# A change to a kernel

A Trainium2 kernel in raw Bass. Each change is traced through the code before it is run; then its result is given, and at the end why.

## The inputs

From the reference program:

~~~python
D_MODEL = 1024
BATCH = 1
SEQ = 512
DEPTH = 1
GDN_HEADS = 8
GDN_DK = 128
GDN_DV = 128
SSD_HEADS = 16
SSD_HEADDIM = 64
SSD_GROUPS = 2
SSD_STATE = 128
CONV_K = 4
CHUNK = 64
D_FF = 2816
FFN_CONV_K = 3
EPS = 1e-6
GDN_QK = GDN_HEADS * GDN_DK
GDN_V = GDN_HEADS * GDN_DV
SSD_D = SSD_HEADS * SSD_HEADDIM
SSD_BC = SSD_GROUPS * SSD_STATE
SSD_HPG = SSD_HEADS // SSD_GROUPS
MIX_WIDTH = GDN_V + SSD_D
GDN_CONV_CH = 2 * GDN_QK + GDN_V
SSD_CONV_CH = SSD_D + 2 * SSD_BC
IN_SPLITS = (GDN_QK, GDN_QK, GDN_V, GDN_V, GDN_HEADS, GDN_HEADS,
             SSD_D, SSD_D, SSD_BC, SSD_BC, SSD_HEADS)
D_IN_PROJ = sum(IN_SPLITS)
DEPTH_2 = 2
Q_BLOCK = 128
NORM_EPS = 1e-6
SB_HEADS = 8
SB_HEAD_DIM = 64
SB_WIDTH = SB_HEADS * SB_HEAD_DIM
POOL_WINDOWS = (2, 4, 8, 16)
POOL_GROUPS = len(POOL_WINDOWS)
POOL_WIDTH = D_MODEL - SB_WIDTH
POOL_GROUP_DIM = POOL_WIDTH // POOL_GROUPS
EVEN_IN_WIDTH = 3 * SB_WIDTH + POOL_WIDTH
EVEN_MIX_WIDTH = SB_WIDTH + POOL_WIDTH
GLA_HEADS = 4
def setup_inputs(seed=0):
    out = dict(first_inputs(seed))
    for name, value in second_inputs(seed + 1).items():
        if name != "x":
            out[name + "_2"] = value
    return out
def setup_inputs(seed=0):
    import zlib
    import numpy as np
    out = dict(_drawn_inputs(seed))
    spreads = {}
    factors = {'ffn_conv_b': 2.775,
     'mix_norm_even_2': 5.283,
     'sb_q_gain_2': 8.0,
     'sb_k_gain_2': 8.0,
     'mix_norm_odd_2': 4.386,
     'gla_b_a_2': 26.933,
     'gla_o_gain_2': 23.639,
     'ffn_norm_2': 4.37,
     'ffn_conv_b_2': 8.0}
    for name, (base, spread) in spreads.items():
        noise = np.random.default_rng([zlib.crc32(name.encode()), seed]).standard_normal(out[name].shape)
        drawn = base * np.exp(spread * noise) if base else spread * noise
        out[name] = __import__('jax').numpy.asarray(drawn.astype(out[name].dtype))
    for name, factor in factors.items():
        out[name] = (out[name] * factor).astype(out[name].dtype)
    return out
~~~

## The kernel

This version passes the check below. Parts that the changes do not touch are left out, as marked.

~~~python
from contextlib import ExitStack
import numpy as np
import concourse.bass as bass
from concourse import mybir
F32 = mybir.dt.float32
F32R = mybir.dt.float32r
ALU = mybir.AluOpType
ACT = mybir.ActivationFunctionType
P = 128
S = 512
D = 1024
KD = D // P
F = 2816
KF = F // P
HALF = KF // 2
TILE = 4 * S
RAW = 4
SPLIT = 2
EPS = 1e-6
def at(base, i, per):
    return base if i is None else base + per * i
class Columns:
    def __init__(self):
        self.start, self.n = {}, 0
    def add(self, name, n):
# ... lines 26 to 36 left out
def program(nc, x_in, w8, w11, par_in, cst_in, small_in, out, plan):
    cols = columns()
    ctx = ExitStack()
    with ctx:
# ... lines 41 to 45 left out
        X = fixed("X", [P, KD * S])
        base_h = top[0]
        HH = fixed("HH", [P, KD * S], F32R)
        HL = fixed("HL", [P, KD * S], F32R)
        Y = nc.alloc_sbuf_tensor_at("Y", [P, KD * S], F32, offset=base_h)
        raw = [fixed(f"raw{j}", [P, HALF * P]) for j in range(RAW)]
        whi = [fixed(f"whi{j}", [P, HALF * P], F32R) for j in range(SPLIT)]
        wlo = [fixed(f"wlo{j}", [P, HALF * P], F32R) for j in range(SPLIT)]
# ... lines 54 to 57 left out
        FREE = top[0]
        TMP = nc.sbuf_usable_end // 32 * 32 - 6 * TILE
        def place(name, n, offset, dt=F32):
            assert offset >= FREE and offset + 4 * n <= nc.sbuf_usable_end, name
            return nc.alloc_sbuf_tensor_at(name, [P, n], dt, offset=offset)
# ... lines 63 to 70 left out
        def tile(t, k):
            return t[:, k * S:(k + 1) * S]
        def dtile(t, k):
            return t[:, bass.ds(k * S, S)]
        sq = [place(f"sq{j}", S, TMP + j * TILE) for j in range(2)]
        hn = [place(f"hn{j}", S, TMP + (2 + j) * TILE) for j in range(2)]
        ln = place("ln", S, TMP + 4 * TILE)
        rs = place("rs", S, TMP + 5 * TILE)
        squares = place("squares", KD * S, FREE + 24 * TILE)
        taps = [place(f"taps{j}", S, TMP + j * TILE) for j in range(4)]
# ... lines 81 to 86 stand in the diff
        sems = {}
        def sem(name):
            if name not in sems:
                sems[name] = ctx.enter_context(nc.semaphore(name))
            return sems[name]
        params_in, small_loaded, x_loaded = sem("params_in"), sem("small_loaded"), [sem(f"x_loaded{j}") for j in range(KD // 2)]
        raw_in = [sem(f"raw_in{j}") for j in range(RAW)]
        w_hi_ready, w_lo_ready = sem("w_hi_ready"), sem("w_lo_ready")
        unit_done = sem("unit_done")
        acc_read = sem("acc_read")
        sq_ready, sq_summed, rms_ready = sem("sq_ready"), sem("sq_summed"), sem("rms_ready")
        sq_added = sem("sq_added")
        hn_ready, hh_ready, h_ready = sem("hn_ready"), sem("hh_ready"), sem("h_ready")
        tap_ready, conv_step = sem("tap_ready"), sem("conv_step")
        silu_ready, prod_ready, fh_ready, f_ready = (sem(n) for n in ("silu_ready", "prod_ready", "fh_ready", "f_ready"))
        scaled = sem("scaled")
        x_ready = sem("x_ready")
# ... lines 104 to 107 left out
        def load_units(sp, src, n0, u0, count):
            kt = src.shape[2] // P
            def group(n0, u0, size, i):
                for j in range(size):
                    u, unit = u0 + j, n0 + j if i is None else i * RAW + (n0 + j)
                    if u >= RAW:
                        sp.wait_ge(w_lo_ready, at(u - RAW + 1, i, RAW))
                    sp.dma_start(raw[u % RAW][:, 0:kt * P],
                                 src[bass.ds(unit, 1), :, :].rearrange("a p c -> p (a c)")
                                 ).then_inc(raw_in[u % RAW], 16)
            head = count % RAW + (RAW if u0 == 0 else 0)
# ... lines 119 to 140 stand in the diff
                    pe.wait_ge(ready[0], ready[1] + k + 1)
                wh, wl = whi[w][:, k * P:(k + 1) * P], wlo[w][:, k * P:(k + 1) * P]
                nc.tensor.matmul(a[:, :], wh, tile(hi, k), start=start and k == 0, stop=False)
                nc.tensor.matmul(a[:, :], wh, tile(lo, k), start=False, stop=False)
                last = nc.tensor.matmul(a[:, :], wl, tile(hi, k), start=False, stop=stop and k == kt - 1)
            if part in (None, 3):
                last.then_inc(unit_done, 1)
        def sums_act(act, c, src, made, n):
            for k in range(n):
                act.wait_ge(*made(k))
                if k >= 2:
                    act.wait_ge(sq_summed, c["ssum"] + k - 1)
                nc.scalar.activation(sq[k % 2][:, :], tile(src, k), ACT.Square).then_inc(sq_ready, 1)
        def rms_act(act, summed, r, width):
            act.wait_ge(sq_summed, summed)
            nc.scalar.activation(ln[:, :], ss[:, :], ACT.Ln, scale=1.0 / width, bias=col("eps")).then_inc(ln_ready, 1)
# ... lines 157 to 172 left out
        def scaled_dve(dve, c, src, gain, used, u0):
            dve.wait_ge(rms_ready, c["rms"] + 1)
            for k in range(KD):
                if k >= 2:
                    dve.wait_ge(used, u0 + k - 1)
                last = nc.vector.scalar_tensor_tensor(out=hn[k % 2][:, :], in0=tile(src, k),
                                                      scalar=col(gain[0], gain[1] + k), in1=rs[:, :],
                                                      op0=ALU.mult, op1=ALU.mult).then_inc(hn_ready, 1)
        POOLED = 4
        def later_act(act, c, gain, made):
            for k in range(KD):
                act.wait_ge(*made(k))
                nc.scalar.activation(tile(HH, k), tile(X, k), ACT.Copy, scale=col(gain[0], gain[1] + k)).then_inc(hh_ready, 1)
                nc.scalar.activation(tile(squares, k), tile(X, k), ACT.Square).then_inc(sq_ready, 1)
            rms_act(act, c["ssum"] + KD - POOLED + 1, c["rms"], D)
        def later_low(dve, c, gain, k):
            dve.wait_ge(hh_ready, c["hh"] + k + 1)
            nc.vector.scalar_tensor_tensor(out=tile(HL, k), in0=tile(X, k), scalar=col(gain[0], gain[1] + k),
                                           in1=tile(HH, k).bitcast(F32), op0=ALU.mult,
                                           op1=ALU.subtract).then_inc(h_ready, 1)
        def later_pool(pool, c):
            for k in range(1, POOLED):
                pool.wait_ge(sq_ready, c["sq"] + k + 1)
# ... lines 196 to 212 stand in the diff
                pool.wait_ge(hh_ready, c["hh"] + k + 1)
                nc.gpsimd.tensor_tensor(tile(HL, k), hn[k % 2][:, :], tile(HH, k).bitcast(F32),
                                        ALU.subtract).then_inc(h_ready, 1)
        def post_act(act, c, later, gain, made):
            rms_act(act, c["ssum"], c["rms"], D)
# ... lines 218 to 240 stand in the diff
            def body(g, i):
                def n(base, per):
                    return at(base + per * g, i, per)
# ... lines 244 to 257 stand in the diff
                        act.wait_ge(prod_ready, n(p0 + j // 2 + 1, 2))
# ... lines 259 to 265 stand in the diff
                def n(base, per):
# ... lines 267 to 284 stand in the diff
                def n(base, per):
                    return at(base + per * g, i, per)
                for b in range(2):
                    pool.wait_ge(silu_ready, n(p0 + b + 1, 2))
                    pool.wait_ge(acc_read, n(t0 + 2 * b + 2, 4))
                    nc.gpsimd.tensor_tensor(taps[2 * b][:, :], taps[2 * b][:, :], taps[2 * b + 1][:, :],
                                            ALU.mult).then_inc(prod_ready, 1)
                    pool.wait_ge(fh_ready, n(p0 + b + 1, 2))
# ... lines 293 to 308 stand in the diff
            def sum_square(k, i=None):
                pe.wait_ge(sq_ready, at(c["sq"] + k + 1, i, 2))
                nc.tensor.matmul(ss[:, :], ones, sq[k % 2][:, :], start=k == 0, stop=k == KD - 1).then_inc(sq_summed, 1)
            def body(g, i):
                for j in range(4):
                    h = j % units
                    multiply(pe, u0 + 4 * g + j, t0 + per * g + j // units, i, 4, per, kt,
                             hi[h] if isinstance(hi, tuple) else hi[:, h * kt * S:(h + 1) * kt * S],
                             lo[h] if isinstance(lo, tuple) else lo[:, h * kt * S:(h + 1) * kt * S],
                             start=h == 0, stop=h == units - 1,
                             ready=(ready[0], ready[1] + h * kt) if g == 0 and j < units else None)
                    if first and g == 0 and j == 0:
                        first()
                    if square and h == 0 and 2 * g + j // 2:
                        sum_square(2 * g + j // 2 - 1, i)
            groups(pe, 2 * units, body)
            if square:
                sum_square(KD - 1)
        def back_act(act, c, kt, units, kt_next, y=None):
            log_exp(act)
# ... lines 329 to 344 stand in the diff
            def body(g, i):
                for j in range(4):
                    if (j + 1) % units == 0:
                        t, k = c["t"] + per * g + j // units, at(per * g + j // units, i, per)
                        x, y = (tile if i is None else dtile)(X, k), dst and (tile if i is None else dtile)(dst, k)
                        dve.wait_ge(unit_done, at(c["u"] + 4 * g + j + 1, i, 4))
                        if dst:
                            nc.vector.tensor_copy(y, acc[t % 2][:, :]).then_inc(acc_read, 1)
# ... lines 353 to 360 stand in the diff
        def scratch(name, tiles):
            t = place(name, tiles * S, off[0])
            off[0] += tiles * TILE
# ... lines 364 to 368 left out
        gla_decay = place("gla_decay", GH * GC, FREE + 43 * TILE)
# ... lines 370 to 372 left out
        gla_sq = [place(f"gla_sq{j}", S, FREE + j * TILE) for j in range(2)]
        gla_rs = [place(f"gla_rs{j}", S, FREE + (2 + j) * TILE) for j in range(4)]
        K0, V0, Q0, R0 = 1, 1 + GH, 1 + 3 * GH, 1 + 4 * GH
# ... lines 376 to 379 left out
        g_sq, g_sum, g_ln, g_rs, g_on = (sem("gla_" + n) for n in ("sq_ready", "sum_done", "ln_ready", "rs_ready", "o_normed"))
        def gla_act(act, c):
# ... lines 382 to 390 stand in the diff
                act.wait_ge(g_ln, h + 1)
                nc.scalar.activation(gla_rs[h][:, :], gla_rs[h][:, :], ACT.Exp, scale=-0.5).then_inc(g_rs, 1)
            def gates(h):
                act.wait_ge(g_diff, h + 1)
                nc.scalar.activation(gla_exp[h % 2][:, :], gla_exp[h % 2][:, :], ACT.Exp,
                                     scale=1 / 16).then_inc(g_exp, 1)
                nc.scalar.activation(gla_decay[:, h * GC:(h + 1) * GC], gla_cum[:, CH - 1:S:CH], ACT.Exp,
                                     scale=1 / 16).then_inc(g_exp, 1)
            log_exp(act)
            read(0, gla_low[0:16, :], rows=16)
            for h in range(GH):
# ... lines 402 to 405 left out
                nc.scalar.activation(gla_abs[:, :], bank[h % 2][:, :], ACT.Abs, bias=col("gla_b", h)).then_inc(g_abs, 1)
# ... lines 407 to 425 left out
            for j in range(2 * GH):
                if j >= 2:
                    act.wait_ge(g_sum, j - 1)
                nc.scalar.activation(gla_sq[j % 2][:, :], tile(gla_o, j), ACT.Square).then_inc(g_sq, 1)
# ... lines 430 to 433 left out
        def gla_o_act(act, n):
            act.wait_ge(g_odone, n + 1)
            nc.scalar.activation(gla_o[:, :].rearrange("p (j t) -> p j t", t=S)[:, :, n * CH:(n + 1) * CH],
                                 bank[4 + n % 2][:, :].rearrange("p (j t) -> p j t", t=CH), ACT.Copy).then_inc(g_ocopied, 1)
        def split_high(act, c):
            for k in range(KD):
                act.wait_ge(hn_ready, c["hn"] + k + 1)
                nc.scalar.activation(tile(HH, k), hn[k % 2][:, :], ACT.Copy).then_inc(hh_ready, 1)
        def gla_dve(dve, c):
# ... lines 443 to 449 stand in the diff
                nc.vector.tensor_tensor(tile(gla_kf, h), tile(gla_kf, h), gla_exp[h % 2][:, :], ALU.mult).then_inc(g_kdec, 1)
            lo(0)
            dve.wait_ge(g_reset, 2)
            for h in range(GH):
                lo(K0 + h)
                b = bank[h % 2]
                dve.wait_ge(g_abs, h + 1)
                nc.vector.tensor_scalar(gla_min[:, :], b[:, :], col("gla_b", h), 0.0, ALU.add, ALU.min).then_inc(g_step, 1)
                dve.wait_ge(g_soft, 2 * h + 2)
                dve.wait_ge(g_step, 3 * h + 1)
                nc.vector.tensor_tensor(gla_min[:, :], gla_min[:, :], gla_abs[:, :], ALU.subtract).then_inc(g_step, 1)
# ... lines 461 to 498 left out
            for k in range(KD):
# ... lines 500 to 505 left out
                nc.vector.tensor_tensor(hn[k % 2][:, :], tile(gla_o, k), tile(gla_r, k), ALU.mult).then_inc(hn_ready, 1)
# ... lines 507 to 510 left out
        def gla_pool(pool, c):
            pool.wait_ge(acc_read, c["t"] + 1)
# ... lines 513 to 516 left out
        def turn(pe, out, src):
            for k in range(4):
                last = nc.tensor.transpose(out[:, k * P:(k + 1) * P], src[:, k * P:(k + 1) * P], ident)
# ... lines 520 to 527 stand in the diff
                    pe.wait_ge(g_ocopied, n - 1)
                for j in range(2 * GH):
                    last = nc.tensor.matmul(bank[4 + n % 2][:, j * CH:(j + 1) * CH],
# ... lines 531 to 546 stand in the diff
                    pe.wait_ge(g_vcopied, j - 1)
                turn(pe, bank[4 + j % 2], tile(gla_vf, j % 2)).then_inc(g_vturned, 1)
            for j in range(2 * GH):
# ... lines 550 to 555 stand in the diff
                    turn_v(2 * GH - 1)
                pe.wait_ge(g_kdec, h + 1)
                if h >= 2:
                    pe.wait_ge(g_kcopied, h - 1)
                turn(pe, bank[2 + h % 2], tile(gla_kf, h)).then_inc(g_kturned, 1)
            for n in range(GC):
                mult(R0 + n)
                pe.wait_ge(g_kcopied, GH)
                pe.wait_ge(g_vcopied, 2 * GH)
                if n >= 2:
                    pe.wait_ge(g_state, 4 * (n - 1))
                lo = CH * (n % 2)
# ... lines 568 to 582 left out
        MH = place("MH", KD * S, off[0], F32R)
# ... lines 584 to 587 left out
        sb_vf, sb_pooled = sb_w, sb_sp
        b_vturned, b_vcopied, b_win, b_count, b_pooled, b_pool = (sem("sb_" + n) for n in (
            "v_turned", "v_copied", "window_step", "counted", "pooled", "pool_projected"))
        b_sq, b_sum, b_ln, b_rs, b_n = (sem("sb_" + n) for n in ("sq_ready", "sum_done", "ln_ready", "rs_ready", "qk_normed"))
# ... lines 592 to 594 left out
        sb_qgain = place("sb_qgain", 1, TMP - 32)
        sb_rs, sb_ln = scratch("sb_rs", 1), scratch("sb_ln", 1)
        def span(kb):
# ... lines 598 to 608 stand in the diff
            def read_qk(m):
                if m >= 2:
                    act.wait_ge(b_n, m - 1)
                if m == 0:
                    act.wait_ge(b_win, 20)
                read(8 + m, tile(sb_raw, m % 2))
                act.wait_ge(acc_read, t0 + 8 + m + 1)
                if m:
                    act.wait_ge(b_sum, m)
                nc.scalar.activation(sq[0][:, :], tile(sb_raw, m % 2), ACT.Square).then_inc(b_sq, 1)
            def rms_qk(m):
                act.wait_ge(b_sum, m + 1)
                if m:
                    act.wait_ge(b_n, m)
                nc.scalar.activation(sb_ln[:, :], bank[5][:, :], ACT.Ln, scale=1 / HD, bias=col("eps")).then_inc(b_ln, 1)
                act.wait_ge(b_ln, m + 1)
# ... lines 625 to 633 stand in the diff
            read_qk(0)
            rms_qk(0)
            high(0)
# ... lines 637 to 641 left out
            for h in range(2 * NP):
                for kb in (3, 2, 1, 0):
# ... lines 644 to 650 left out
                    nc.scalar.activation(a, a, ACT.Ln, bias=1.0).then_inc(b_soft, 1)
# ... lines 652 to 661 left out
                    high(4 + h // 2 - 1)
            high(7)
        def sb_dve(dve, c):
# ... lines 665 to 671 stand in the diff
                                      bank[j % 2][:, :].rearrange("p (c v) -> p c v", c=4)).then_inc(b_vcopied, 1)
            def to_hn(k, wait, src, scalar):
                dve.wait_ge(*wait)
                if k >= 2:
                    dve.wait_ge(h_ready, c["h"] + k - 1)
                nc.vector.tensor_scalar(hn[k % 2][:, :], src, scalar, None, ALU.mult).then_inc(hn_ready, 1)
            def pooled(g):
# ... lines 679 to 684 left out
                nc.vector.scalar_tensor_tensor(out=tile(sb_pooled, g % 2), in0=win, scalar=1.0 / w, in1=tile(sb_xb, g),
                                               op0=ALU.mult, op1=ALU.subtract).then_inc(b_pooled, 1)
            def normed(m):
                dve.wait_ge(b_rs, m + 1)
                dst = tile((sb_qn, sb_kn)[m % 2], m // 2 % 2)
                if m >= 4:
                    dve.wait_ge(b_arg, 8 * (m // 2 - 1))
# ... lines 692 to 700 stand in the diff
                if j:
                    pooled(j - 1)
                if j >= 2:
                    to_hn(j - 2, (b_pool, j - 1), bank[2 + j % 2][:, :], col("pool_scale", j - 2))
            dve.wait_ge(b_gain, 1)
            lo(8)
# ... lines 707 to 725 left out
        def sb_pool(pool, c):
            step = 0
            for g in range(4):
                src, win = tile(sb_xb, g), tile(sb_win, g % 2)
                pool.wait_ge(acc_read, c["t"] + 4 + g + 1)
                for d in range(g + 1):
# ... lines 732 to 737 left out
                    nc.gpsimd.tensor_tensor(dst[:, sh:S], src[:, sh:S], src[:, 0:S - sh], ALU.add).then_inc(b_win, 1)
                    src, step = dst, step + 2
            for k in range(KD):
                pool.wait_ge(hh_ready, c["hh"] + k + 1)
                nc.gpsimd.tensor_tensor(tile(ML, k), hn[k % 2][:, :], tile(MH, k).bitcast(F32),
# ... lines 743 to 750 stand in the diff
                if g >= 2:
                    pe.wait_ge(hn_ready, c["hn"] + g - 1)
                nc.tensor.matmul(bank[2 + g % 2][:, :], small[:, S + g * P:S + (g + 1) * P], tile(sb_pooled, g % 2),
                                 start=True, stop=True).then_inc(b_pool, 1)
            def sum_qk(m):
# ... lines 756 to 758 left out
                nc.tensor.matmul(bank[5][:, :], halves, sq[0][:, :], start=True, stop=True).then_inc(b_sum, 1)
            def scores(h):
# ... lines 761 to 763 left out
                if h == 0:
                    pe.wait_ge(hn_ready, c["hn"] + 4)
# ... lines 766 to 783 left out
            def values(h):
                r = slice(HD * (h % 2), HD * (h % 2) + HD)
                pe.wait_ge(b_w, 4 * h + 4)
                if h and h % 2 == 0:
                    pe.wait_ge(hn_ready, c["hn"] + 4 + h // 2)
# ... lines 789 to 792 left out
            def turn_v(j):
                pe.wait_ge(acc_read, t0 + j + 1)
# ... lines 795 to 809 stand in the diff
            mult(8)
            project_pool(2)
# ... lines 812 to 882 left out
        def sums_exp_act(act):
# ... lines 884 to 886 left out
            for table, sign in ((t_sum, 1.0), (t_negsum, -1.0)):
                nc.scalar.activation(table[:, :].rearrange("p (c n) -> p c n", c=NC), sums, ACT.Copy,
                                     scale=sign).then_inc(a_steps, 1)
# ... lines 890 to 931 left out
        def slot_act(act, s, j):
            act.wait_ge(unit_done, at(s.u + j + 1, s.i, 4))
            split_hi(act, s.u + j + 2, s.i, 4, KD)
            if j < s.taps:
# ... lines 936 to 938 left out
                nc.scalar.activation(tile(conv_out, j), acc[(s.t + j) % 2][:, :], ACT.Identity, scale=conv_col(s, j, 3),
                                     bias=conv_col(s, j, 4)).then_inc(c_tap, 1)
# ... lines 941 to 965 left out
        def slot_pe(pe, s, j, part=None):
# ... lines 967 to 978 left out
        def gdn_act(act, s, h0, i):
            def n(base, per=1):
                return at(base + per * h0, i, per)
            def rms(k, width, src, out):
# ... lines 983 to 986 left out
            def decays(out, sign, sums, ready, step):
                for k in range(NC):
                    nc.scalar.activation(chunk(out, k), chunk(bank[4], k), ACT.Relu, scale=sign,
                                         bias=head_col(sums, 8 * k, h0, i)).then_inc(s_relu, 1)
# ... lines 991 to 1264 left out
        def rest_act(act, c, k):
# ... lines 1266 to 1268 left out
            if REST[k][1]:
                w = cols.start["ssd_conv"] + 5 * REST[k][1]
                nc.scalar.activation(REST[k][0][:, :], acc[t % 2][:, :], ACT.Identity, scale=par[:, w + 3:w + 4],
                                     bias=par[:, w + 4:w + 5]).then_inc(c_tap, 1)
# ... lines 1273 to 1292 left out
        def rest_pe(pe, c, k, part=None):
            u, t, _ = unit_counts(c, k)
            multiply(pe, u, t, None, 0, 0, KD, HH, HL, part=part)
        def ssd_act(act, c):
# ... lines 1297 to 1308 left out
            def gate(g):
                log_exp(act)
                for k in range(4):
                    act.wait_ge(d_yg, 4 * g + k + 1)
                    if k >= 2:
                        act.wait_ge(d_sum, 4 * g + k - 1)
                    nc.scalar.activation(sd_sq[k % 2][:, :], sd_x[g][k], ACT.Square).then_inc(d_sq, 1)
                act.wait_ge(d_sum, 4 * g + 4)
                nc.scalar.activation(sd_t[:, :], bank[3][:, :], ACT.Ln, scale=1 / 512, bias=col("eps")).then_inc(d_ln, 1)
                act.wait_ge(d_ln, g + 1)
                nc.scalar.activation(sd_t[:, :], sd_t[:, :], ACT.Exp, scale=-0.5).then_inc(d_rs, 1)
# ... lines 1320 to 1526 left out
        def l1_pool(pool, c):
            pool.wait_ge(a_dve, 4)
            decays_pool(pool, 0, None)
            heads(pool, c, lambda eng, s, h0, i: gdn_pool(eng, s, h0, i))
            ssd_pool(pool, c)
        def l1_pe(pe, c):
            multiply(pe, c["u"], c["t"], None, 0, 0, KD, HH, HL, ready=(h_ready, c["h"] - KD))
            gdn_first(c, pe=pe)
# ... lines 1535 to 1546 stand in the diff
                    n[key] += more
            elif kind == "later":
                stages.append((kind, arg, c, made))
                for key, more in LATER:
                    n[key] += more
                n["norm"] = c
            elif kind == "post":
                for key, more in (("rms", 1), ("hn", KD), ("x", KD)):
                    n[key] += more
                made = lambda k, x0=c["x"]: (x_ready, x0 + k + 1)
                later = dict(n)
# ... lines 1558 to 1594 left out
        def _(sp):
# ... lines 1596 to 1622 left out
        def _(act):
# ... lines 1624 to 1649 left out
        def _(dve):
# ... lines 1651 to 1656 left out
            for kind, arg, c, more in stages:
# ... lines 1658 to 1675 left out
                elif kind == "project":
                    back_dve(dve, c, KD, 1, None if more else KD)
                elif kind == "down":
                    back_dve(dve, c, HALF, 2, None if more else KD, Y if arg else None)
        @block.gpsimd
        def _(pool):
            for kind, arg, c, more in stages:
                if kind == "norm":
                    norm_pool(pool, c)
# ... lines 1685 to 1691 stand in the diff
                elif kind == "sb":
                    sb_pool(pool, c)
                elif kind == "gla":
                    gla_pool(pool, c)
                elif kind == "up":
                    up_pool(pool, c)
        @block.tensor
        def _(pe):
            pe.wait_ge(params_in, 32)
            for kind, arg, c, more in stages:
# ... lines 1702 to 1707 left out
                elif kind == "project1":
                    back_pe(pe, c, KD, 2, (HH, OH), (HL, OL), (h_ready, c["h"] - 2 * KD), square=True,
                            first=lambda: ssd_sums(pe, 1))
# ... lines 1711 to 1720 left out
def units(w, kt):
# ... lines 1722 to 1742 left out
def kernel(**a):
# ... lines 1744 to 1765 left out
    taps = np.concatenate([a["gdn_conv_w"], np.zeros((1, 3 * D), np.float32)])
    put("conv", taps.reshape(5, 3, 8, P).transpose(3, 2, 1, 0).reshape(P, -1))
    taps = np.concatenate([a["ssd_conv_w"], a["ssd_conv_b"][None]]).reshape(5, 12, P)
    put("ssd_conv", taps[:, [8, 10, 0, 1, 2, 3, 9, 11, 4, 5, 6, 7]].transpose(2, 1, 0).reshape(P, -1))
    put("rows", np.tile(np.concatenate([a[n] for n in ("gdn_dt_bias", "ssd_dt_bias", "gdn_a_log", "ssd_a_log")]), (P, 1)))
# ... lines 1771 to 1777 left out
    first = [np.concatenate([b_a, a_a, dt_s, np.zeros((D, P - 32), np.float32)], axis=1)]
# ... lines 1779 to 1786 left out
    w8 = [np.concatenate(first, axis=1), a["w_out"], pairs(a["w_up"]), np.concatenate(even, axis=1), even_out,
# ... lines 1788 to 1800 left out
~~~

## The check

Each version is built for the chip and then run in the instruction-level simulator with its race detector on. The run must end, and the outputs must be finite and agree with the reference within bounds. A version can fail by a data race, a semaphore race, a deadlock, NaN or inf, wrong values, a read of memory that it has not written, or a refusal by the build. The simulator fills memory that was never written with NaN and refuses most reads of bytes that still belong to an earlier tile.

## Change 1, to the kernel above

~~~diff
--- before.py
+++ after.py
@@ -81,6 +81,10 @@
         FH = place("FH", KF * S, FREE, F32R)
         FL = place("FL", KF * S, FREE + KF * TILE, F32R)
         assert FREE + 2 * KF * TILE <= TMP
+        first_weights = {}
+        for at0 in (0, 8, 16):
+            first_weights[at0] = [tuple(place(f"first_{n}{at0}_{j}", KD * P, FREE + (at0 + 4 * j + 2 * m) * TILE, F32R)
+                                        for m, n in enumerate(("hi", "lo"))) for j in range(2)]
         acc = [ctx.enter_context(nc.psum_tensor(f"acc{j}", [P, S], F32)) for j in range(2)]
         bank = [ctx.enter_context(nc.psum_tensor(f"bank{j}", [P, S], F32)) for j in range(2, 8)]
         ss = bank[0]
@@ -119,22 +123,51 @@
             group(n0, u0, head, None)
             with sp.Fori(0, (count - head) // RAW) as i:
                 group(n0 + head, u0 + head, RAW, i)
-        def split_hi(act, u, i, per, kt):
-            j = u % SPLIT
+        def split_hi(act, u, i, per, kt, first=None):
+            hi = whi[u % SPLIT] if first is None else first[0]
             act.wait_ge(raw_in[u % RAW], at(16 * (u // RAW + 1), i, 16 * per // RAW))
-            if u >= SPLIT:
+            if u >= SPLIT and first is None:
                 act.wait_ge(unit_done, at(u - SPLIT + 1, i, per))
-            nc.scalar.activation(whi[j][:, 0:kt * P], raw[u % RAW][:, 0:kt * P], ACT.Copy).then_inc(w_hi_ready, 1)
-        def split_lo(dve, u, i, per, kt):
-            j = u % SPLIT
+            nc.scalar.activation(hi[:, 0:kt * P], raw[u % RAW][:, 0:kt * P], ACT.Copy).then_inc(w_hi_ready, 1)
+        def split_lo(dve, u, i, per, kt, first=None):
+            hi, lo = (whi[u % SPLIT], wlo[u % SPLIT]) if first is None else first
             dve.wait_ge(w_hi_ready, at(u + 1, i, per))
-            nc.vector.tensor_tensor(wlo[j][:, 0:kt * P], raw[u % RAW][:, 0:kt * P],
-                                    whi[j][:, 0:kt * P].bitcast(F32), ALU.subtract).then_inc(w_lo_ready, 1)
-        def multiply(pe, u, t, i, per, per_t, kt, hi, lo, start=True, stop=True, ready=None, part=None):
+            nc.vector.tensor_tensor(lo[:, 0:kt * P], raw[u % RAW][:, 0:kt * P],
+                                    hi[:, 0:kt * P].bitcast(F32), ALU.subtract).then_inc(w_lo_ready, 1)
+        def last_splits(split, eng, u, j, kt, nxt):
+            if nxt is None:
+                split(eng, u, None, 0, kt)
+            elif j == 2:
+                for m in range(2):
+                    split(eng, u + m, None, 0, kt, nxt[m])
+                split(eng, u + 2, None, 0, kt)
+            else:
+                split(eng, u + 2, None, 0, kt)
+        def accum(c, j):
+            spare = c["spare"]
+            return spare[j] if j < len(spare) else acc[(c["t"] + j) % 2]
+        def fan(pe, c, hi, lo, ready, after=None):
+            u0, n = c["u"], len(c["spare"])
+            w = [c["first"][j] if j < 2 else (whi[(u0 + j) % SPLIT], wlo[(u0 + j) % SPLIT]) for j in range(n)]
+            pe.wait_ge(w_lo_ready, u0 + n)
+            for k in range(KD):
+                pe.wait_ge(ready[0], ready[1] + k + 1)
+                for j in range(n):
+                    a, (wh, wl) = c["spare"][j], (x[:, k * P:(k + 1) * P] for x in w[j])
+                    nc.tensor.matmul(a[:, :], wh, tile(hi, k), start=k == 0, stop=False)
+                    nc.tensor.matmul(a[:, :], wh, tile(lo, k), start=False, stop=False)
+                    last = nc.tensor.matmul(a[:, :], wl, tile(hi, k), start=False, stop=k == KD - 1)
+                    if k == KD - 1:
+                        last.then_inc(unit_done, 1)
+                if after and k in after:
+                    after[k]()
+        def multiply(pe, u, t, i, per, per_t, kt, hi, lo, start=True, stop=True, ready=None, part=None, free=None):
             w, a = u % SPLIT, acc[t % 2]
             if not part:
                 pe.wait_ge(w_lo_ready, at(u + 1, i, per))
-                if start and t >= 2:
+                if free is not None:
+                    pe.wait_ge(acc_read, free)
+                elif start and t >= 2:
                     pe.wait_ge(acc_read, at(t - 1, i, per_t))
             for k in range(kt) if part is None else range(kt * part // 4, kt * (part + 1) // 4):
                 if ready:
@@ -196,17 +229,19 @@
                 if k > 1:
                     pool.wait_ge(sq_added, c["add"] + k - 1)
                 nc.gpsimd.tensor_tensor(tile(squares, 0), tile(squares, 0), tile(squares, k), ALU.add).then_inc(sq_added, 1)
-        def later_pe(pe, c):
-            for k in range(POOLED, KD):
+        def later_pe(pe, c, k0=POOLED, k1=KD):
+            for k in range(k0, k1):
                 pe.wait_ge(sq_ready, c["sq"] + k + 1)
                 nc.tensor.matmul(ss[:, :], ones, tile(squares, k), start=k == POOLED, stop=False).then_inc(sq_summed, 1)
+            if k1 < KD:
+                return
             pe.wait_ge(sq_added, c["add"] + POOLED - 1)
             nc.tensor.matmul(ss[:, :], ones, tile(squares, 0), start=False, stop=True).then_inc(sq_summed, 1)
         def scale(dve, c, j, i=None, per=0, u=None):
             dve.wait_ge(unit_done, at(c["u"] + j + 1, i, per))
             if j == 0:
                 dve.wait_ge(rms_ready, c["rms"])
-            a = acc[(c["t"] + j) % 2]
+            a = accum(c, j)
             nc.vector.tensor_tensor(a[:, :], a[:, :], rs[:, :], ALU.mult).then_inc(scaled, 1)
         def norm_pool(pool, c):
             for k in range(KD):
@@ -218,23 +253,23 @@
             later_act(act, later, gain, made)
         def post_dve(dve, c, y, gain, later, later_gain):
             dve.wait_ge(rms_ready, c["rms"] + 1)
-            for k in range(KD + 2):
-                if k >= 2 and k < KD:
-                    dve.wait_ge(x_ready, c["x"] + k - 1)
+            for k in range(KD + 1):
                 if k < KD:
+                    if k >= 2:
+                        dve.wait_ge(x_ready, c["x"] + k - 1)
                     nc.vector.scalar_tensor_tensor(out=hn[k % 2][:, :], in0=tile(y, k), scalar=col(gain[0], gain[1] + k),
                                                    in1=rs[:, :], op0=ALU.mult, op1=ALU.mult).then_inc(hn_ready, 1)
-                if k >= 2:
-                    later_low(dve, later, later_gain, k - 2)
-        def post_pool(pool, c):
-            for k in range(KD):
-                pool.wait_ge(hn_ready, c["hn"] + k + 1)
-                nc.gpsimd.tensor_tensor(tile(X, k), tile(X, k), hn[k % 2][:, :], ALU.add).then_inc(x_ready, 1)
-        def groups(eng, count, body):
-            body(0, None)
-            if count > 2:
-                with eng.Fori(0, count - 2) as i:
-                    body(1, i)
+                if k:
+                    later_low(dve, later, later_gain, k - 1)
+                if k < KD:
+                    dve.wait_ge(hn_ready, c["hn"] + k + 1)
+                    nc.vector.tensor_tensor(tile(X, k), tile(X, k), hn[k % 2][:, :], ALU.add).then_inc(x_ready, 1)
+        def groups(eng, count, body, single=1):
+            for g in range(single):
+                body(g, None)
+            if count > single + 1:
+                with eng.Fori(0, count - single - 1) as i:
+                    body(single, i)
             body(count - 1, None)
         def up_act(act, c):
             u0, t0, p0 = c["u"], c["t"], c["pair"]
@@ -244,14 +279,15 @@
                 for j in range(4):
                     u, p = u0 + 4 * g + j, p0 + 2 * g + j // 2
                     act.wait_ge(unit_done, n(u0 + j + 1, 4))
-                    split_hi(act, u + 2, i, 4, HALF if g == KF // 2 - 1 and j >= 2 else KD)
+                    if g or j >= 2:
+                        split_hi(act, u + 2, i, 4, HALF if g == KF // 2 - 1 and j >= 2 else KD)
                     act.wait_ge(scaled, n(c["scaled"] + j + 1, 4))
                     if p >= 2:
                         act.wait_ge(f_ready, n(p0 + j // 2 - 1, 2))
                     k = n((c["ffn"] * 2 * KF + j) * 4, 16)
                     w = (lambda m: col("ffn", k + m)) if i is None else (lambda m: dcol("ffn", k + m))
-                    nc.scalar.activation(taps[j][:, :], acc[(t0 + j) % 2][:, :], ACT.Identity, scale=w(2),
-                                         bias=w(3)).then_inc(tap_ready, 1)
+                    a = accum(c, 4 * g + j)
+                    nc.scalar.activation(taps[j][:, :], a[:, :], ACT.Identity, scale=w(2), bias=w(3)).then_inc(tap_ready, 1)
                     if j % 2:
                         act.wait_ge(acc_read, n(t0 + j, 4))
                         nc.scalar.activation(taps[j - 1][:, :], taps[j - 1][:, :], ACT.Silu).then_inc(silu_ready, 1)
@@ -259,7 +295,7 @@
                         pair = n(j // 2, 2)
                         o = tile(FH, pair) if i is None else dtile(FH, pair)
                         nc.scalar.activation(o, taps[j - 1][:, :], ACT.Copy).then_inc(fh_ready, 1)
-            groups(act, KF // 2, body)
+            groups(act, KF // 2, body, 2)
         def up_dve(dve, c):
             u0, t0 = c["u"], c["t"]
             def body(g, i):
@@ -267,18 +303,20 @@
                     return at(base + per * g, i, per)
                 for j in range(4):
                     scale(dve, c, 4 * g + j, i, 4)
-                    split_lo(dve, u0 + 4 * g + j + 2, i, 4, HALF if g == KF // 2 - 1 and j >= 2 else KD)
+                    if g or j >= 2:
+                        split_lo(dve, u0 + 4 * g + j + 2, i, 4, HALF if g == KF // 2 - 1 and j >= 2 else KD)
+                    a = accum(c, 4 * g + j)
                     k = n((c["ffn"] * 2 * KF + j) * 4, 16)
                     w = (lambda m: col("ffn", k + m)) if i is None else (lambda m: dcol("ffn", k + m))
                     dve.wait_ge(tap_ready, n(c["tap"] + j + 1, 4))
-                    nc.vector.scalar_tensor_tensor(out=taps[j][:, 1:S], in0=acc[(t0 + j) % 2][:, 0:S - 1], scalar=w(1),
+                    nc.vector.scalar_tensor_tensor(out=taps[j][:, 1:S], in0=a[:, 0:S - 1], scalar=w(1),
                                                    in1=taps[j][:, 1:S], op0=ALU.mult,
                                                    op1=ALU.add).then_inc(conv_step, 1)
                     dve.wait_ge(conv_step, n(c["conv"] + j + 1, 4))
-                    nc.vector.scalar_tensor_tensor(out=taps[j][:, 2:S], in0=acc[(t0 + j) % 2][:, 0:S - 2], scalar=w(0),
+                    nc.vector.scalar_tensor_tensor(out=taps[j][:, 2:S], in0=a[:, 0:S - 2], scalar=w(0),
                                                    in1=taps[j][:, 2:S], op0=ALU.mult,
                                                    op1=ALU.add).then_inc(acc_read, 1)
-            groups(dve, KF // 2, body)
+            groups(dve, KF // 2, body, 2)
         def up_pool(pool, c):
             t0, p0 = c["t"], c["pair"]
             def body(g, i):
@@ -293,16 +331,21 @@
                     pair = n(b, 2)
                     o, h = (tile(FL, pair), tile(FH, pair)) if i is None else (dtile(FL, pair), dtile(FH, pair))
                     nc.gpsimd.tensor_tensor(o, taps[2 * b][:, :], h.bitcast(F32), ALU.subtract).then_inc(f_ready, 1)
-            groups(pool, KF // 2, body)
+            groups(pool, KF // 2, body, 2)
         def up_pe(pe, c):
             u0, t0 = c["u"], c["t"]
+            spare = len(c["spare"])
             def body(g, i):
+                if g == 0:
+                    first_units(pe, c)
                 for j in range(4):
-                    multiply(pe, u0 + 4 * g + j, t0 + 4 * g + j, i, 4, 4, KD, HH, HL,
-                             ready=(h_ready, c["h"] - KD) if g == 0 and j == 0 else None)
-                    if g == 0 and j == 0:
-                        later_pe(pe, c["norm"])
-            groups(pe, KF // 2, body)
+                    m = 4 * g + j
+                    if m >= spare:
+                        multiply(pe, u0 + m, t0 + m, i, 4, 4, KD, HH, HL, free=t0 if m < spare + 2 else None)
+            groups(pe, KF // 2, body, 2)
+        def first_units(pe, c):
+            fan(pe, c, HH, HL, (h_ready, c["h"] - KD), {KD - 2: lambda: later_pe(pe, c["norm"], POOLED, KD - 1)})
+            later_pe(pe, c["norm"], KD - 1)
         def back_pe(pe, c, kt, units, hi, lo, ready, square=False, first=None):
             u0, t0 = c["u"], c["t"]
             per = 4 // units
@@ -329,16 +372,16 @@
             def body(g, i):
                 for j in range(4):
                     act.wait_ge(unit_done, at(c["u"] + 4 * g + j + 1, i, 4))
-                    u, last = c["u"] + 4 * g + j + 2, g == 2 * units - 1 and j >= 2
-                    if not (last and kt_next is None):
-                        split_hi(act, u, i, 4, kt_next if last else kt)
                     if y and j % 2:
                         k = 2 * g + j // 2
-                        act.wait_ge(acc_read, at(c["t"] + k + 1, i, 2))
                         if k >= 2:
                             act.wait_ge(sq_summed, at(c["ssum"] + k - 1, i, 2))
-                        nc.scalar.activation(sq[k % 2][:, :], tile(y, k) if i is None else dtile(y, at(k, i, 2)),
-                                             ACT.Square).then_inc(sq_ready, 1)
+                        nc.scalar.activation(sq[k % 2][:, :], acc[(c["t"] + k) % 2][:, :], ACT.Square).then_inc(sq_ready, 1)
+                    u, last = c["u"] + 4 * g + j + 2, g == 2 * units - 1 and j >= 2
+                    if last and kt_next:
+                        last_splits(split_hi, act, u, j, kt_next, c["next_first"])
+                    elif not last:
+                        split_hi(act, u, i, 4, kt)
             groups(act, 2 * units, body)
         def back_dve(dve, c, kt, units, kt_next, dst=None):
             per = 4 // units
@@ -353,8 +396,10 @@
                         else:
                             nc.vector.tensor_tensor(x, x, acc[t % 2][:, :], ALU.add).then_inc(acc_read, 1)
                     u, last = c["u"] + 4 * g + j + 2, g == 2 * units - 1 and j >= 2
-                    if not (last and kt_next is None):
-                        split_lo(dve, u, i, 4, kt_next if last else kt)
+                    if last and kt_next:
+                        last_splits(split_lo, dve, u, j, kt_next, c["next_first"])
+                    elif not last:
+                        split_lo(dve, u, i, 4, kt)
             groups(dve, 2 * units, body)
         GH, GC, CH = 4, 8, 64
         off = [FREE]
@@ -382,9 +427,10 @@
             u0, t0 = c["u"], c["t"]
             def read(j, out, func=ACT.Copy, scale=1.0, rows=P):
                 act.wait_ge(unit_done, u0 + j + 1)
-                split_hi(act, u0 + j + 2, None, 0, KD)
+                if j >= 2:
+                    split_hi(act, u0 + j + 2, None, 0, KD)
                 act.wait_ge(scaled, c["scaled"] + j + 1)
-                nc.scalar.activation(out, acc[(t0 + j) % 2][0:rows, :], func, scale=scale).then_inc(acc_read, 1)
+                nc.scalar.activation(out, accum(c, j)[0:rows, :], func, scale=scale).then_inc(acc_read, 1)
             def head_rms(h):
                 act.wait_ge(g_sum, 2 * h + 2)
                 nc.scalar.activation(gla_rs[h][:, :], bank[h][:, :], ACT.Ln, scale=1 / 256, bias=col("eps")).then_inc(g_ln, 1)
@@ -443,7 +489,8 @@
             u0, t0 = c["u"], c["t"]
             def lo(j):
                 scale(dve, c, j)
-                split_lo(dve, u0 + j + 2, None, 0, KD)
+                if j >= 2:
+                    split_lo(dve, u0 + j + 2, None, 0, KD)
             def kdec(h):
                 dve.wait_ge(g_exp, 2 * h + 1)
                 dve.wait_ge(acc_read, t0 + K0 + h + 1)
@@ -520,8 +567,8 @@
             return last
         def gla_pe(pe, c):
             u0, t0 = c["u"], c["t"]
-            def mult(j, ready=None):
-                multiply(pe, u0 + j, t0 + j, None, 0, 0, KD, HH, HL, ready=ready)
+            def mult(j):
+                multiply(pe, u0 + j, t0 + j, None, 0, 0, KD, HH, HL, free=t0 if j < len(c["spare"]) + 2 else None)
             def o_step(n):
                 pe.wait_ge(g_state, 4 * n + 4)
                 if n >= 2:
@@ -531,16 +578,17 @@
                                             gla_s[:, (n % 2) * 1024 + j * P:(n % 2) * 1024 + (j + 1) * P],
                                             tile(gla_q, j // 2)[:, n * CH:(n + 1) * CH], start=True, stop=True)
                 last.then_inc(g_odone, 1)
-            pe.wait_ge(small_loaded, 16)
-            mult(0, ready=(h_ready, c["h"] - KD))
-            later_pe(pe, c["norm"])
-            for h in range(GH):
-                mult(K0 + h)
+            def gate(h):
                 pe.wait_ge(acc_read, t0 + 1)
                 if h >= 2:
                     pe.wait_ge(g_step, 3 * (h - 2) + 1)
                 nc.tensor.matmul(bank[h % 2][:, :], small[0:16, h * P:(h + 1) * P], gla_low[0:16, :],
                                  start=True, stop=True).then_inc(g_gate, 1)
+            pe.wait_ge(small_loaded, 16)
+            first_units(pe, c)
+            for h in range(1, GH):
+                mult(K0 + h)
+                gate(h - 1)
             def turn_v(j):
                 pe.wait_ge(acc_read, t0 + V0 + j + 1)
                 if j >= 2:
@@ -550,6 +598,8 @@
                 mult(V0 + j)
                 if j:
                     turn_v(j - 1)
+                else:
+                    gate(GH - 1)
             for h in range(GH):
                 mult(Q0 + h)
                 if h == 0:
@@ -598,11 +648,14 @@
             return slice(kb * P, S)
         def sb_act(act, c):
             u0, t0 = c["u"], c["t"]
-            def read(j, out):
+            def read(j, out, turned=0):
                 act.wait_ge(unit_done, u0 + j + 1)
-                split_hi(act, u0 + j + 2, None, 0, KD)
+                if j >= 2:
+                    split_hi(act, u0 + j + 2, None, 0, KD)
+                if turned:
+                    act.wait_ge(b_vturned, turned)
                 act.wait_ge(scaled, c["scaled"] + j + 1)
-                nc.scalar.activation(out, acc[(t0 + j) % 2][:, :], ACT.Copy).then_inc(acc_read, 1)
+                nc.scalar.activation(out, accum(c, j)[:, :], ACT.Copy).then_inc(acc_read, 1)
             def high(k):
                 act.wait_ge(hn_ready, c["hn"] + k + 1)
                 nc.scalar.activation(tile(MH, k), hn[k % 2][:, :], ACT.Copy).then_inc(hh_ready, 1)
@@ -625,9 +678,7 @@
                 nc.scalar.activation(sb_rs[:, :], sb_ln[:, :], ACT.Exp, scale=-0.5).then_inc(b_rs, 1)
             nc.scalar.activation(sb_qgain[:, :], col("sb_gain"), ACT.Copy, scale=HD ** -0.5).then_inc(b_gain, 1)
             for j in range(4):
-                if j >= 2:
-                    act.wait_ge(b_vturned, j - 1)
-                read(j, tile(sb_vf, j % 2))
+                read(j, tile(sb_vf, j % 2), j - 1 if j >= 2 else 0)
             for j in range(4):
                 read(4 + j, tile(sb_xb, j))
             log_exp(act)
@@ -665,7 +716,8 @@
             u0, t0 = c["u"], c["t"]
             def lo(j):
                 scale(dve, c, j)
-                split_lo(dve, u0 + j + 2, None, 0, KD)
+                if j >= 2:
+                    split_lo(dve, u0 + j + 2, None, 0, KD)
             def turned(j):
                 dve.wait_ge(b_vturned, j + 1)
                 nc.vector.tensor_copy(sb_vtok[:, :].rearrange("p (c v) -> p c v", c=4)[:, :, j * P:(j + 1) * P],
@@ -692,9 +744,12 @@
                 gain = sb_qgain[:, 0:1] if m % 2 == 0 else col("sb_gain", 1)
                 nc.vector.scalar_tensor_tensor(out=dst, in0=tile(sb_raw, m % 2), scalar=gain,
                                                in1=sb_rs[:, :], op0=ALU.mult, op1=ALU.mult).then_inc(b_n, 1)
-            for j in range(4):
+            for j in range(3):
                 lo(j)
-                turned(j - 1) if j else None
+            turned(0)
+            lo(3)
+            turned(1)
+            turned(2)
             for j in range(4):
                 lo(4 + j)
                 turned(3) if j == 0 else None
@@ -743,8 +798,8 @@
                                         ALU.subtract).then_inc(h_ready, 1)
         def sb_pe(pe, c):
             u0, t0 = c["u"], c["t"]
-            def mult(j, ready=None):
-                multiply(pe, u0 + j, t0 + j, None, 0, 0, KD, HH, HL, ready=ready)
+            def mult(j):
+                multiply(pe, u0 + j, t0 + j, None, 0, 0, KD, HH, HL, free=t0 if j < len(c["spare"]) + 2 else None)
             pe.wait_ge(small_loaded, 16)
             def project_pool(g):
                 pe.wait_ge(b_pooled, g + 1)
@@ -795,15 +850,15 @@
                 if j >= 2:
                     pe.wait_ge(b_vcopied, j - 1)
                 turn(pe, bank[j % 2], tile(sb_vf, j % 2)).then_inc(b_vturned, 1)
-            for j in range(4):
-                mult(j, ready=(h_ready, c["h"] - KD) if j == 0 else None)
-                if j == 0:
-                    later_pe(pe, c["norm"])
-                if j:
-                    turn_v(j - 1)
+            first_units(pe, c)
+            mult(3)
+            turn_v(0)
             for j in range(4):
                 mult(4 + j)
                 if j == 0:
+                    turn_v(1)
+                    turn_v(2)
+                if j == 1:
                     turn_v(3)
                 if j >= 2:
                     project_pool(j - 2)
@@ -1535,12 +1590,18 @@
             pe.wait_ge(a_steps, 8)
             heads(pe, c, lambda eng, s, h0, i: gdn_pe(eng, s, h0, i))
             ssd_pe(pe, c)
-        n = dict(u=0, t=0, sq=0, rms=0, hn=0, h=0, ffn=0, pair=0, scaled=0, ssum=0, add=0, hh=0, tap=0, conv=0, x=0, w8=0, w11=0)
+        SPARE = {"up": (1, 2, 3), "sb": (2, 3, 4), "gla": (4, 5)}
+        FIRST = {("project1", None): 1, ("down", True): 0, ("project", "MH"): 2, ("down", False): 0, ("project", "HH"): 0}
+        n = dict(next_first=None, u=0, t=0, sq=0, rms=0, hn=0, h=0, ffn=0, pair=0, scaled=0, ssum=0, add=0, hh=0, tap=0, conv=0, x=0, w8=0, w11=0)
         made = lambda k: (x_loaded[k // 2], 16)
         stages = []
         LATER = (("sq", KD), ("ssum", KD - POOLED + 1), ("add", POOLED - 1), ("rms", 1), ("hh", KD), ("h", KD))
         for at_, (kind, arg) in enumerate(plan):
             c = dict(n)
+            if kind in SPARE:
+                many, at0 = (3 if plan[at_ - 1][0] == "post" else 2), 8 * FIRST[plan[at_ - 2]]
+                c["spare"], c["first"] = [bank[b] for b in SPARE[kind][:many]], first_weights[at0]
+                stages[-2][2]["next_first"] = first_weights[at0]
             if kind == "norm":
                 stages.append((kind, arg, c, made))
                 for key, more in (("sq", KD), ("ssum", KD), ("rms", 1), ("hn", KD), ("hh", KD), ("h", KD)):
@@ -1685,7 +1746,6 @@
                 elif kind == "later":
                     later_pool(pool, c)
                 elif kind == "post":
-                    post_pool(pool, c)
                     later_pool(pool, more[1])
                 elif kind == "l1":
                     l1_pool(pool, c)
~~~

### Trace

1. Hunks in order.
 - `first_weights`: tuples of hi/lo tiles at FREE + 0, 8 and 16 tiles, inside the FH/FL span.
 - `split_hi`, `split_lo`: an optional `first` pair; `last_splits`, `accum` and `fan` are new; `multiply` gains `free`. Semaphores: w_hi_ready, w_lo_ready, unit_done, acc_read.
 - `later_pe`: split by k0/k1. `scale`: uses `accum`.
 - `post_dve`: takes over the X add from the removed `post_pool`.
 - `groups`: gains `single`; the up functions pass 2 and skip splits at g 0, j below 2.
 - `up_pe`: starts with `first_units`.
 - `back_act`: Square reads acc instead of `y` and drops its acc_read wait; the tail of `back_act`/`back_dve` calls `last_splits`.
 - gla and sb: `accum`, moved `gate` and `turn_v`, splits only for j >= 2.
 - Stage table: SPARE, FIRST, `c["spare"]`, `c["first"]`, `next_first`.

2. `first_weights` sizes. One tile is KD*P = 1024 floats = 4096 bytes = 2 TILE (TILE is 2048). For at0 = 0, offsets are 0, 2, 4, 6 tiles; for 8, 8 to 14; for 16, 16 to 22, ending at 24. `squares` starts at FREE + 24 TILE, so the two only touch. Whether the chosen range is dead while a back stage still reads its operands (FH for down, MH for project) depends partly on left-out lines. For ("down", True), at0 = 0 holds the early FH tiles, and down's second half reads HALF tiles from HALF*S onward. With units = 2 each output tile reads both halves, so unit u0-2 (h = 0) reads FH tiles 0 to 10 and is finished at ACT's j = 2 wait, but unit u0-1 (h = 1) reads tiles 11 to 21. The first tiles cover 0 to 7, so that overwrite is ordered by `unit_done` c.u+4g+3.

3. Unit numbering at the end of a back stage. `back_act` runs `groups(act, 2 * units, body)`, so the last g is 2*units-1. There u = c["u"] + 4g + j + 2. At j = 2 that is c["u"] + 8*units, exactly the next stage's first unit; call it U. At j = 3, u = U + 1. Under the new code j = 2 with `nxt` set does `split(eng, u + m, ..., nxt[m])` for U and U+1, then `split(eng, u + 2, None, 0, kt)` for U+2. At j = 3 the `else` does `split(eng, u + 2, ...)` for U+3. So four units are split ahead, matching the skipped j = 0, 1 splits in `up_act`, `read` and `lo`. Raw slots: U to U+3 occupy the four raw buffers, and the loader waits for w_lo_ready u-3, already satisfied or met by earlier splits.

4. Does the split of U+2 have its slot when it runs? It is called without `first`, so `first is None` and `hi = whi[(U+2) % 2]`. The guard is `if u >= SPLIT and first is None: act.wait_ge(unit_done, at(u - SPLIT + 1, i, per))`. With u = U+2, i = None, the value is U+2-2+1 = U+1. The last real user of that buffer is U-2, because U and U+1 went to `first_weights`; a wait of U-1 would have covered it. The value demanded instead means that units 0 through U have all finished, U being a unit of the next stage.

5. Who raises unit_done to U+1? The increments printed are `last.then_inc(unit_done, 1)` in `multiply` and the one in `fan`. The back stage's last unit U-1 brings the count to U. The next comes from `fan` at k = KD-1 for j = 0. So ACT, still in the body of `back_act` at g last, j = 2, stands until `fan` has run all eight k of the next stage.

6. Can `fan` run with ACT standing there? It first does `pe.wait_ge(w_lo_ready, u0 + n)`. For n = 3 (after a post) this needs w_lo of U+2, which `split_lo` makes only after `dve.wait_ge(w_hi_ready, U+3)`, the blocked ACT instruction's own increment. That is a direct cycle. For n = 2 (after a later) w_lo reaches U+2 from units U and U+1, so that wait passes.

7. The n = 2 case continues: `pe.wait_ge(ready[0], ready[1] + k + 1)` with h_ready, c["h"] - KD. Those h_ready increments come from `later_low` on DVE, which waits for hh_ready from `later_act`. ACT executes its stages in order, and `later_act` comes after the back stage's end. ACT is stopped at the U+2 split, so hh_ready never comes, nor h_ready. DVE is itself stopped in its back stage at `split_lo` U+2, waiting for w_hi_ready U+3. ScalarE and VectorE queues are strict FIFO by the Trainium skill (PSUM page), so nothing later can slip past. This is a cycle as well: ACT waits on PE, PE on DVE, DVE on ACT.

8. Could the branch be skipped? It needs `last and kt_next` and `c["next_first"]` not None. The stage loop sets `stages[-2][2]["next_first"] = first_weights[at0]` for each up, sb and gla. At that moment stages[-1] is the later or post and stages[-2] the back stage, whose dict is the same `c` passed to `back_act` and `back_dve`. `kt_next` is KD unless it is the last projection, and the last back stage has no SPARE stage behind it. So every such back stage enters the branch, project1 first.

9. Remaining places. In `back_act` the Square reads acc[t % 2] after only unit_done, while DVE's `tensor_copy` reads the same bank after only unit_done. The Trainium skill's PSUM page says ScalarE and VectorE reads of one bank and quadrant collide, reads included. PE's rewrite is held by `sum_square(k)` waiting sq_ready before tile k+2, so only the read pair is open. This arises where y is given, which the down stage with Y matches; the first back stage of the plan comes earlier and has already stopped.

10. `post_dve`: hn[k % 2] at k >= 2 waits x_ready k-1, the add of k-2 that read it; the add waits its own hn_ready; `later_low(k-1)` waits hh_ready, which ACT issues after x_ready k. That order closes. `multiply` with `free=t0` covers the two first acc units, since earlier tiles end at t0.

11. Weighing. The stop at the U+2 split is certain on every schedule and comes at the first back stage that feeds an up, before the down stage where the two PSUM reads are possible.

Verdict before the run: it deadlocks (chance of passing: 4 in 100).

### Result

The version failed with a data race.

~~~text
PsumBankConflict: PSUM bank conflict (core 0): Activation READ(acc1) and the earlier DVE READ(acc1) both use PSUM bank 1, partitions 0-31, and nothing orders them: the earlier instruction is DVE instruction #530 and engine Activation is only synchronized with DVE instructions through #528.
Prior Instruction I-4362 : DVE TensorCopy wait:S[unit_done]>=55 out=[dt.float32@Y1_126_set:[[4096, 128], [1, 512]]] in=[dt.float32@acc1_set:[[512, 128], [1, 512]]]  update:S[acc_read]++1
Current Instruction I-1487 : ACT Activation wait:S[unit_done]>=55 out=[dt.float32@sq0_64_set:[[512, 128], [1, 512]]] in=[dt.float32@acc1_set:[[512, 128], [1, 512]], 0, 1, 0] func=ActivationFunctionType.Square  update:S[sq_ready]++1
~~~

## Trying a fix

Step 9 found this pair: DVE's TensorCopy and ACT's Square both read acc1 on unit_done>=55, unordered. ACT must wait for that copy's acc_read. Steps 4 to 7 also hold: U+2 and U+3 wait on unfinished units although unit_done already frees their slots, so both splits need patching.

~~~diff
--- before.py
+++ after.py
@@ -141,7 +141,7 @@
                 for m in range(2):
                     split(eng, u + m, None, 0, kt, nxt[m])
-                split(eng, u + 2, None, 0, kt)
+                split(eng, u + 2, None, 0, kt, (whi[u % SPLIT], wlo[u % SPLIT]))
             else:
-                split(eng, u + 2, None, 0, kt)
+                split(eng, u + 2, None, 0, kt, (whi[u % SPLIT], wlo[u % SPLIT]))
         def accum(c, j):
             spare = c["spare"]
@@ -377,4 +377,5 @@
                         if k >= 2:
                             act.wait_ge(sq_summed, at(c["ssum"] + k - 1, i, 2))
+                        act.wait_ge(acc_read, at(c["t"] + k + 1, i, 2))
                         nc.scalar.activation(sq[k % 2][:, :], acc[(c["t"] + k) % 2][:, :], ACT.Square).then_inc(sq_ready, 1)
                     u, last = c["u"] + 4 * g + j + 2, g == 2 * units - 1 and j >= 2
~~~

The copy now precedes Square, and `sum_square` keeps PE from rewriting that bank before Square ends. Passing the ordinary pair drops only the wait for units U and U+1; the body has already waited for U-1 and U, which frees both slots. Overlaps between the first-weight tiles and scratch in left-out lines remain the main risk. The printed counts close, so a pass is likelier than not. Chance of passing: 83 in 100.

The patched version passed the check.

The run confirms that the patched version, not run on a chip, passes. The restored `acc_read` wait puts the copy before the Square, and PE's rewrite still follows `sq_ready`: a cure. It gives up the dropped wait, and with it any overlap of Square and copy, while Square still reads `acc`. The U+2 and U+3 hunk breaks the cycle on paper, but no run tested it alone. The forecast's main risk concerned left-out lines.

## Why change 1 failed

The PSUM page of the Trainium skill decides the race, and the run's message agrees: two engines on one bank and quadrant collide, reads included. Before the change, Square read Y1 after waiting for `acc_read`, so ACT did not touch the bank here. By that page a chip would be harmed wherever the two reads overlap in time, with error 1004 and mostly wrong data in the readers; not run there.

For the splits, the waits ahead of a write must cover the buffer's last real user, and must not need work that itself waits for that write.

The trace in hindsight. Step 9 found the pair, then misplaced it: "This arises where y is given, which the down stage with Y matches; the first back stage of the plan comes earlier and has already stopped." Two things went unchecked.

First, the printed project1 call has `square=True`, so PE waits there for `sq_ready`, which the Square must supply. The read pair is therefore in the first back stage too. DVE's call there is left out, but the message fits: by `IN_SPLITS` and the first block of 128 columns the stage before has 1 + 32 + 20 = 53 units, so `unit_done>=55` is project1's g = 0, j = 1.

Second, within any such stage the Square and copy run from the first odd j, while the bad split needs `g == 2 * units - 1 and j >= 2`. With units = 2, g = 0, j = 1 comes long before g = 3, j = 2. Step 11 repeats the wrong order.

Steps 4 to 7 hold as arithmetic: the split of U+2 demanded U+1. No run showed that hang, because the checker stopped earlier. In the patched version it is gone: the two splits name their ordinary buffers as `first`, which skips the guard, and the body's own `unit_done` waits, U-1 at j = 2 and U at j = 3, cover the last users.

To carry over. When a change lets two different engines touch one PSUM bank and quadrant, check that some chain of waits orders the two accesses, even when both are reads. Before ranking that against a later hang, find the first loop trip at which each occurs.
